# A change to a kernel

A Trainium2 kernel in Tile. Each change is traced through the code before it is run; then its result is given, and at the end why.

## The inputs

From the reference program:

~~~python
D_MODEL = 1024
BATCH = 1
SEQ = 1024
DEPTH = 1
CHUNK = 64
N_MEM = 256
NORM_EPS = 1e-6
RW_HEAD = 64
RW_HEADS = D_MODEL // RW_HEAD
RW_WIDTH = RW_HEADS * RW_HEAD
RW_DECAY_RANK = 64
RW_ICLR_RANK = 64
RW_GATE_RANK = 160
RW_LN_EPS = 64e-5
RW_COLS = 3 * RW_WIDTH + RW_DECAY_RANK + RW_ICLR_RANK + RW_GATE_RANK
RW_SPLITS = (RW_WIDTH, 2 * RW_WIDTH, 3 * RW_WIDTH,
             3 * RW_WIDTH + RW_DECAY_RANK,
             3 * RW_WIDTH + RW_DECAY_RANK + RW_ICLR_RANK)
HG_KEY = 128
HG_HEADS = D_MODEL // HG_KEY
HG_VAL = D_MODEL // HG_HEADS
HG_WIDTH = HG_HEADS * HG_KEY
HG_VWIDTH = HG_HEADS * HG_VAL
HG_COLS = 2 * HG_WIDTH + 2 * HG_VWIDTH
HG_SPLITS = (HG_WIDTH, 2 * HG_WIDTH, 2 * HG_WIDTH + HG_VWIDTH)
GATE_COLS = 2 * D_MODEL
IN_COLS = RW_COLS + HG_COLS + GATE_COLS
XA_HEADS = 4
XA_HEAD = D_MODEL // XA_HEADS
D_FF = ((8 * D_MODEL + 3 * 256 - 1) // (3 * 256)) * 256
kernel_name = 'rwkv7_hgrn2_griffin_merge_block'
_drawn_inputs = setup_inputs
def setup_inputs(seed: int = 0) -> dict:
    key = jax.random.key(seed)
    ks = iter(jax.random.split(key, 32))
    L, D = DEPTH, D_MODEL
    def nrm(shape, scale):
        return scale * jax.random.normal(next(ks), shape, jnp.float32)
    def gain(shape):
        return 1.0 + nrm(shape, 0.02)
    return {
        'x': nrm((BATCH, SEQ, D), 1.0),
        'mem': nrm((BATCH, N_MEM, D), 1.0),
        'norm_mix_g': gain((L, D)),
        'w_in': nrm((L, D, IN_COLS), D ** -0.5),
        'rw_mu': jax.random.uniform(next(ks), (L, RW_COLS), jnp.float32),
        'rw_w0': -1.0 + nrm((L, RW_WIDTH), 0.5),
        'rw_w2': nrm((L, RW_DECAY_RANK, RW_WIDTH), 0.5 * RW_DECAY_RANK ** -0.5),
        'rw_a0': nrm((L, RW_WIDTH), 0.1),
        'rw_a2': nrm((L, RW_ICLR_RANK, RW_WIDTH), 0.5 * RW_ICLR_RANK ** -0.5),
        'rw_g2': nrm((L, RW_GATE_RANK, RW_WIDTH), RW_GATE_RANK ** -0.5),
        'rw_k_k': 0.85 + nrm((L, RW_WIDTH), 0.02),
        'rw_k_a': gain((L, RW_WIDTH)),
        'rw_r_k': nrm((L, RW_HEADS, RW_HEAD), 0.1),
        'rw_ln_w': gain((L, RW_WIDTH)),
        'rw_ln_b': nrm((L, RW_WIDTH), 0.02),
        'hg_lb_logits': nrm((L + 1, HG_WIDTH), 0.5),
        'hg_norm_g': gain((L, HG_VAL)),
        'w_out': nrm((L, D, D), D ** -0.5),
        'norm_xa_g': gain((L, D)),
        'norm_mem_g': gain((L, D)),
        'xa_wq': nrm((L, D, D), D ** -0.5),
        'xa_wk': nrm((L, D, D), D ** -0.5),
        'xa_wv': nrm((L, D, D), D ** -0.5),
        'xa_wo': nrm((L, D, D), D ** -0.5),
        'norm_ffn_g': gain((L, D)),
        'ffn_w1': nrm((L, D, D_FF), D ** -0.5),
        'ffn_w3': nrm((L, D, D_FF), D ** -0.5),
        'ffn_w2': nrm((L, D_FF, D), D_FF ** -0.5),
        'norm_final_g': gain((D,)),
    }
def setup_inputs(seed=0):
    import zlib
    import numpy as np
    out = dict(_drawn_inputs(seed))
    spreads = {}
    factors = {'norm_mix_g': 3.561,
     'rw_w2': 2.93,
     'rw_a0': 3.72,
     'rw_k_k': 64.0,
     'rw_k_a': 8.0,
     'rw_ln_w': 64.0,
     'rw_ln_b': 64.0,
     'hg_lb_logits': 2.853,
     'hg_norm_g': 21.666,
     'norm_xa_g': 8.0,
     'norm_mem_g': 8.0,
     'norm_ffn_g': 22.387,
     'norm_final_g': 7.475}
    for name, (base, spread) in spreads.items():
        noise = np.random.default_rng([zlib.crc32(name.encode()), seed]).standard_normal(out[name].shape)
        drawn = base * np.exp(spread * noise) if base else spread * noise
        out[name] = __import__('jax').numpy.asarray(drawn.astype(out[name].dtype))
    for name, factor in factors.items():
        out[name] = (out[name] * factor).astype(out[name].dtype)
    return out
~~~

## The kernel

This version passes the check below. Parts that the changes do not touch are left out, as marked.

~~~python
import math
from contextlib import ExitStack
import concourse.bass as bass
import concourse.tile as tile
from concourse import mybir
from concourse.masks import make_identity
from concourse._compat import with_exitstack
F32 = mybir.dt.float32
F32R = mybir.dt.float32r
AF = mybir.ActivationFunctionType
ALU = mybir.AluOpType
AX = mybir.AxisListType
PSUM = bass.MemoryType.PSUM
DRAM = bass.MemoryType.DRAM
P = 128
D = 1024
S = 1024
KT = D // P
HALF = 512
# ... lines 20 to 25 left out
HGC = 4096
class Pace:
    QUEUES = (("tensor", "PE"), ("scalar", "ACT"), ("vector", "DVE"), ("gpsimd", "POOL"), ("sync", "SP"))
    def __init__(self):
        self.free = {name: 0.0 for _, name in self.QUEUES}
        self.done, self.read, self.used, self.place = {}, {}, {}, {}
        self.held = set()
# ... lines 33 to 39 left out
            def tile(self, shape, dtype, **kw):
                t = pool.tile(shape, dtype, **kw)
                b = kw.get("bufs", bufs)
                ring = pace.rings.setdefault((name, kw.get("tag", kw["name"])), (b, []))[1]
                if len(ring) >= b:
                    pace.place[t.name] = pace.used.get(ring[-b], 0.0)
                ring.append(t.name)
                return t
# ... lines 48 to 53 left out
    def scratch(self, pool, shape, tag, bufs):
        return pool.tile(shape, F32, tag=tag, name=tag, bufs=bufs)
# ... lines 56 to 58 left out
    def drop(self, *ts):
        for t in ts:
            self.held.remove(t.name)
# ... lines 62 to 66 left out
    def switches(self, func):
        return func is not None and func != self.table
# ... lines 69 to 85 left out
    def note(self, e, op, a, kw):
# ... lines 87 to 89 left out
        start = max([self.free[e], self.place.get(aps[0].name, 0.0)] + [self.done.get(x.name, 0.0) for x in aps[1:]])
        late = 0.1
        if op == "dma_start":
# ... lines 93 to 97 left out
            self.landings.append(self.dma + 1.1)
            late = self.landings[-1] - start - took
        elif e == "PE":
            took, late = self.matmul(aps, op), 0.25
        elif e == "ACT":
# ... lines 103 to 107 left out
        elif e == "DVE":
# ... lines 109 to 112 left out
        elif e == "POOL":
            if kw.get("op") == ALU.pow:
                took = self.port(e, start, 0.47 + 0.156 * n, False)
            elif op == "memset":
# ... lines 117 to 120 left out
        self.free[e] = end = start + took
# ... lines 122 to 127 left out
    def port(self, e, start, took, keeps):
# ... lines 129 to 132 left out
        if keeps:
            self.shared[e].append((start, start + took))
        return took
    def matmul(self, aps, op):
        left, right = (aps[2], aps[1]) if op == "transpose" else (aps[1], aps[2])
        cols = math.prod(right.shape[1:])
        rows, outs = (next(t for t in (32, 64, 128) if t >= n) for n in (right.shape[0], math.prod(left.shape[1:])))
# ... lines 140 to 148 left out
def tile_trunk(ctx, tc, x, mem, norm_mix_g, w_in, rw_mu, rw_w0, rw_w2, rw_a0, rw_a2, rw_g2,
               rw_k_k, rw_k_a, rw_r_k, rw_ln_w, rw_ln_b, hg_lb_logits, hg_norm_g, w_out,
               norm_xa_g, norm_mem_g, xa_wq, xa_wk, xa_wv, xa_wo,
# ... lines 152 to 169 left out
    def load_vectors(pool):
# ... lines 171 to 175 left out
        at = 0
        for name, src, n in (("mu", rw_mu[0], RWC), ("w0", rw_w0[0], D), ("a0", rw_a0[0], D), ("kk", rw_k_k[0], D),
                             ("ka", rw_k_a[0], D), ("rk", rw_r_k[0].rearrange("h k -> (h k)"), D),
                             ("lb0", hg_lb_logits[0], D), ("lb1", hg_lb_logits[1], D), ("xa", norm_xa_g[0], D),
                             ("ffn", norm_ffn_g[0], D), ("mem", norm_mem_g[0], D)):
            VI[name] = at
            r = n // P
            nc.sync.dma_start(out=rows[at:at + r, :], in_=src[0:r * P].rearrange("(r c) -> r c", c=P))
            at += r
            if n % P:
                for a in range(3):
                    nc.sync.dma_start(out=rows[at:at + 1, 32 * a:32 * a + 32], in_=src[r * P:n].unsqueeze(0))
                at += 1
    def vectors(rows, psp):
# ... lines 190 to 197 left out
        nc.vector.tensor_tensor(lbm[:, 1, :], lg0, lbm[:, 0, :], op=ALU.subtract)
        nc.vector.tensor_tensor(lbm[:, 2, :], lg1, lbm[:, 0, :], op=ALU.subtract)
# ... lines 200 to 224 left out
    def split(hi, lo, src, hi_eng="act", lo_eng="pool"):
        if hi_eng == "act":
            nc.scalar.activation(hi, src, AF.Copy)
        else:
            nc.vector.tensor_copy(hi, src)
        e = nc.gpsimd if lo_eng == "pool" else nc.vector
        e.tensor_tensor(lo, src, hi.bitcast(F32), op=ALU.subtract)
    def load_split(pool, src, k0, n, hi, lo, step, bufs, alt=False, **eng):
        s3 = src.rearrange("(k p) c -> p k c", p=P)
        kt = s3.shape[1]
        for k in range(0, kt, step):
            raw = pool.tile([P, step, n], F32, tag="wraw", name="wraw", bufs=bufs)
            nc.sync.dma_start(out=raw, in_=s3[:, k:k + step, :])
            if alt:
                eng = dict(lo_eng=("pool", "dve")[k // step % 2])
            split(hi[:, k0 + k:k0 + k + step, :], lo[:, k0 + k:k0 + k + step, :], raw, **eng)
    def mm3(ps, ah, al, bh, bl, first, last):
        nc.tensor.matmul(ps, ah, bh, start=first, stop=False)
        nc.tensor.matmul(ps, ah, bl, start=False, stop=False)
        nc.tensor.matmul(ps, al, bh, start=False, stop=last)
    def normalize(src, pool, junk=None):
        n = len(src)
        ss = pool.tile([P, 3, 8], F32, tag="ss", name="ss", bufs=2)
        if junk is None:
            junk = pool.tile([P, D], mybir.dt.bfloat16, tag="junk", name="junk", bufs=1)
        for i in range(n):
            nc.scalar.activation(junk, src[i], AF.Square, accum_out=ss[:, 0, i:i + 1])
        rstd(ss[:, 2, 0:n], ss[:, 0, 0:n], ss[:, 1, 0:n], n, 1.0 / D, EPS)
        for i in range(n):
            nc.vector.tensor_scalar(src[i], src[i], ss[:, 2, i:i + 1], None, op0=ALU.mult)
    def transpose_split(src, g, hi, lo, tsl, psp, tag="tr", k0=0, kn=KT):
        n = len(src)
        for k in range(k0, k0 + kn):
            pt = psp.tile([P, HALF], F32, tag=tag, name="pt")
            for i in range(n):
                nc.tensor.transpose(pt[:, i * P:(i + 1) * P], src[i][:, k * P:(k + 1) * P], ident)
            h, l, pt = hi[:, k - k0, tsl], lo[:, k - k0, tsl], pt[:, 0:n * P]
            if g is None:
                nc.scalar.activation(h, pt, AF.Copy)
                nc.vector.tensor_tensor(l, pt, h.bitcast(F32), op=ALU.subtract)
            else:
                nc.scalar.activation(h, pt, AF.Copy, scale=vc(g, k))
                nc.vector.scalar_tensor_tensor(l, pt, vc(g, k), h.bitcast(F32), op0=ALU.mult, op1=ALU.subtract)
    def load_tokens(pool, src, t0, n):
        ts4 = []
        for i in range(t0, t0 + n):
            t = pool.tile([P, D], F32, tag="h", name="tok")
            nc.sync.dma_start(out=t, in_=src[i * P:(i + 1) * P, :])
            ts4.append(t)
        return ts4
    def scratch(name, shape):
        return dram.tile(shape, F32, name=name)
    yd = scratch("y_d", [KT, NHALF, P, HALF])
    ard = scratch("ar_d", [8, NHALF, P, 8, P])
    bkd = scratch("bk_d", [8, NHALF, P, 8, P])
    vd_ = scratch("v_d", [S, D])
    zd = scratch("z_d", [2, S // P, P, HALF])
    gd = scratch("g_d", [KT, NHALF, P, HALF])
    yad = scratch("ya_d", [S, D])
    sad = scratch("sa_d", [KT, NHALF, P, HALF])
    sbd = scratch("sb_d", [KT, NHALF, P, HALF])
# ... lines 286 to 292 stand in the diff
    uh = upool.tile([P, KT, S], F32R, name="uh")
    ul = upool.tile([P, KT, S], F32R, name="ul")
    eLall = upool.tile([P, 8, NHALF, 8], F32, name="eLall")
    wpool = mix.enter_context(tpool(name="w_in", bufs=2))
    def load_w(col, n=P):
        hi = wpool.tile([P, KT, P], F32R, tag="whi", name="whi")
        lo = wpool.tile([P, KT, P], F32R, tag="wlo", name="wlo")
        load_split(wpool, w_in[0, :, col:col + n], 0, n, hi[:, :, 0:n], lo[:, :, 0:n], 4, 2, alt=True)
        return hi, lo
    U8 = mybir.dt.uint8
    C = 128
    rst = const.tile([P, HALF], mybir.dt.bfloat16, name="rst128")
    gnc = const.tile([P, 1], F32, name="gnc")
    mk = {h: const.tile([P, P], U8, name=f"mk{h}") for h in (0, 4)}
    def hgrn_constants(pool):
        nc.gpsimd.memset(rst, 1.0)
        nc.gpsimd.memset(rst.rearrange("p (c t) -> p c t", t=C)[:, :, 0:1], 0.0)
        nc.sync.dma_start(out=gnc, in_=hg_norm_g[0].unsqueeze(1))
        same = {}
        for m in (1, 8, 4):
            d = same[m] = pool.tile([P, P], F32, name=f"same{m}")
            nc.gpsimd.memset(d, 1.0)
# ... lines 315 to 325 left out
        nc.vector.tensor_tensor(diff, same[8], same[4], op=ALU.subtract)
        nc.vector.tensor_tensor(mk[4], diff, same[1], op=ALU.mult)
        nc.vector.tensor_tensor(diff, same[4], same[8], op=ALU.subtract)
        nc.vector.tensor_scalar(diff, diff, 1.0, None, op0=ALU.add)
        nc.vector.tensor_tensor(mk[0], diff, same[1], op=ALU.mult)
    def project_fm(pool, w, h, n=P, tag="proj"):
        ps = pool.tile([P, HALF], F32, tag=tag, name="pproj")
        sl = slice(h * HALF, (h + 1) * HALF)
        for k in range(KT):
            mm3(ps[0:n, :], w[0][:, k, 0:n], w[1][:, k, 0:n], uh[:, k, sl], ul[:, k, sl], k == 0, k == KT - 1)
        return ps
    def project_tm(ps, w, i):
        ts_ = slice(i * P, (i + 1) * P)
        for k in range(KT):
            mm3(ps, uh[:, k, ts_], ul[:, k, ts_], w[0][:, k, :], w[1][:, k, :], k == 0, k == KT - 1)
    def rw_prep(rctx):
        cp = rctx.enter_context(tpool(name="rp_c", bufs=1))
        fp = rctx.enter_context(tpool(name="rp_f", bufs=2))
        pp = rctx.enter_context(tpool(name="rp_p", bufs=3, space=PSUM))
        pz = rctx.enter_context(tpool(name="rp_z", bufs=3, space=PSUM))
        pt_ = rctx.enter_context(tpool(name="rp_t", bufs=1, space=PSUM))
        def shifted(dst, w, mui, h, carry, n=P):
            ps = project_fm(pp, w, h, n)
# ... lines 349 to 353 left out
            nc.scalar.activation(m[0:n, 1:HALF + 1], ps[0:n], AF.Copy, scale=vc("mu", mui)[0:n])
# ... lines 355 to 358 left out
        rst64 = cp.tile([P, HALF], mybir.dt.bfloat16, name="rst64")
        nc.gpsimd.memset(rst64, 1.0)
        nc.gpsimd.memset(rst64.rearrange("p (c t) -> p c t", t=64)[:, :, 0:1], 0.0)
        lw = cp.tile([P, S], F32R, tag="xh", name="lw")
        la = cp.tile([P, S], F32R, tag="xl", name="la")
        LR = ((lw, slice(0, 64), slice(64, 128)), (la, slice(64, 128), slice(0, 64)))
        cl = cp.tile([P, 3], F32, name="cl")
        def lora(w, h):
# ... lines 367 to 371 left out
            for t, own, other in LR:
                split(t[own, sl], low[own, :], lo_x[own, :])
                nc.sync.dma_start(out=t[other, sl].bitcast(F32), in_=low[own, :].bitcast(F32))
        cols = [c for j in range(D // P) for c in (D + j * P, j * P, 2 * D + j * P)] + [3 * D + 128]
        ahead, tiles = [], {}
        def column():
            if cols:
                ahead.append(load_w(cols.pop(0)))
            return ahead.pop(0)
        def tile_inputs(j):
            w2r = fp.tile([P, 2, P], F32, tag="w2r", name="w2r", bufs=1)
            for n, w2 in enumerate((rw_w2, rw_a2)):
# ... lines 384 to 387 left out
            nc.scalar.activation(w2h, w2r, AF.Copy)
            for n, (_, own, _) in enumerate(LR):
                nc.gpsimd.tensor_tensor(w2l[own, :], w2r[own, n, :], w2h[own, n, :].bitcast(F32), op=ALU.subtract)
# ... lines 391 to 395 left out
            for n, mui in enumerate((8 + j, j, 16 + j)):
                if j == n == 0:
                    ahead.append(load_w(cols.pop(0)))
# ... lines 399 to 404 left out
        def factors(j, h):
# ... lines 406 to 412 left out
            for n, (dst, bias) in enumerate(((sg, "w0"), (aa, "a0"))):
                t, own, _ = LR[n]
                ps = pz.tile([P, HALF], F32, tag="z", name="pza")
                nc.tensor.matmul(ps, w2h[:, n, :], t[:, sl], start=True, stop=False)
                nc.tensor.matmul(ps, w2l[own, :], t[own, sl], start=False, stop=True)
# ... lines 418 to 432 left out
            AR = fp.tile([P, 8, 3, 64], F32, tag="AR", name="AR")
# ... lines 434 to 436 left out
            nc.gpsimd.tensor_tensor(AR[:, :, 1, :], c8(r), E[:, :, 1:65], op=ALU.mult)
            for hh in range(2):
                hs = slice(64 * hh, 64 * hh + 64)
                nc.vector.tensor_tensor(AR[hs, :, 2 * hh, :], c8(ka)[hs], E[hs, :, 0:64], op=ALU.mult)
                nc.sync.dma_start(out=ard[j, h, hs, :, :],
                                  in_=AR[hs, :, hh:hh + 2, :].rearrange("p c a t -> p c (a t)"))
# ... lines 443 to 465 left out
            nc.scalar.activation(Vt, pv, AF.Copy)
# ... lines 467 to 476 left out
        with tpool(name="a0", bufs=2) as a0:
            flat = lambda t: t.rearrange("p c t -> p (c t)")
            bk = [flat(fp.tile([P, 8, P], F32, tag="BK", name="tok")) for _ in range(2)]
            ar = [fp.tile([P, 8, 3, 64], F32, tag="AR", name="tok").rearrange("p c a t -> p (c a t)")[:, 0:D]
                  for _ in range(2)]
            vz = [flat(fp.tile([P, 2, HALF], F32, tag="VZ", name="tok")) for _ in range(2)]
            xs = bk + ar + [a0.tile([P, D], F32, tag="h", name="tok") for _ in range(2)] + \
                [cp.tile([P, S], F32, tag="yh", name="tok"), vz[0]]
# ... lines 485 to 490 left out
            gm, rows = next(lv)
            normalize(xs[0:2], a0, junk)
            normalize(xs[2:4], a0, junk)
            w = load_w(3 * D)
            load_x(4, 5, 6, 7)
            next(inputs)
            next(lv, None)
# ... lines 498 to 505 left out
            next(inputs)
            lora(w, 1)
            ms = [flat(fp.tile([P, 8, P], F32, tag="BK", name="tok")) for _ in range(NMT)]
# ... lines 509 to 511 left out
            for n in range(2):
                m = [a0.tile([P, 4, NM], F32R, tag="h", name="mTs") for _ in range(2)]
                transpose_split(ms, "mem", *m, slice(0, NM), pz, "z", k0=4 * n, kn=4)
# ... lines 515 to 517 left out
        consts = hgrn_constants(cp)
# ... lines 519 to 536 left out
        w3 = tuple(wpool.tile([P, KT, P], F32R, tag=tg, name=tg) for tg in ("whi", "wlo"))
# ... lines 538 to 540 left out
        def gate_weights(c):
            cs = slice(c * HALF, (c + 1) * HALF)
            raw = fp.tile([P, HALF], F32, tag="k", name="g2r", bufs=4)
# ... lines 544 to 547 left out
            raw = fp.tile([P, HALF], F32, tag="k", name="g2r", bufs=4)
# ... lines 549 to 578 left out
                    ps = pp.tile([P, HALF], F32, tag="proj", name="pg")
# ... lines 580 to 582 left out
                        gt = fp.tile([P, 2, HALF], F32, tag=("AR", "VZ")[jj % 2], name="gt")
# ... lines 584 to 610 left out
    def mixing(mctx):
        pace = Pace()
        gp = pace.pool(mctx, tpool, name="hg_f", bufs=1)
        jp = pace.pool(mctx, tpool, name="rc_j", bufs=2)
        cp = pace.pool(mctx, tpool, name="mx_c", bufs=1)
# ... lines 616 to 619 left out
        pp = pace.pool(mctx, tpool, name="mx_pp", bufs=2, space=PSUM)
        ph = pace.pool(mctx, tpool, name="mx_ph", bufs=1, space=PSUM)
        wp = pace.wrap(wpool, "w_in", 2)
# ... lines 623 to 633 left out
        pk = cp.tile([P, 4, 16], U8, name="pk")
# ... lines 635 to 641 left out
        at = 0
        procs = []
        locks, flags = set(), set()
        SLOTS = 8
        def on(engine, *tiles, first=0, room=(), over=(), cond=None, func=None, prio=0.0):
            return engine, tiles, first, room, cond, func, prio, over
        def pe(*tiles, **kw):
            return on("PE", *tiles, **kw)
        def start(gen):
            p = [gen, None, len(started)]
            started.append(p)
            procs.append(p)
            resume(p)
# ... lines 655 to 659 left out
        def due(p):
            _, tiles, first, room, cond, _, _, over = p[1]
# ... lines 662 to 665 left out
        def lock(name):
            return lambda: name not in locks
        def either(took=0.7):
            d, g = pace.free["DVE"] + took, pace.free["POOL"] + 1.2 * took
            return nc.vector if d <= g else nc.gpsimd
# ... lines 671 to 679 left out
        NJ = 2 * (S // P)
        PERIOD = 41
        steps = [0] * (NJ + 2)
# ... lines 683 to 696 left out
        def job(n):
# ... lines 698 to 700 left out
            AR = ARs[n % 2]
# ... lines 702 to 709 left out
            for b, c4 in enumerate((slice(0, 4), slice(4, 8))):
                yield pe(BK, AR, first=PERIOD * n, room=W2,
                         cond=lambda: n < 1 or ((n < 2 or (steps[n - 2] >= 6 and ("py", n - 2) in flags)) and ("Ad", n - 1) in flags))
# ... lines 713 to 833 left out
            Z = states[n]
# ... lines 835 to 928 left out
        def values(n, i, j0):
            yield on("SP", room=((jp, "Z", 1),), cond=lambda: n < 2 or steps[n - 2] >= 6)
            Z = states[n] = jp.tile([P, 8, 2, 64], F32, tag="Z", name="Z")
# ... lines 932 to 949 left out
        def merge(j, h):
# ... lines 951 to 954 left out
            else:
                tags, pool = ("zb", "msa", "msb"), fp
                yield on("SP", yad, sad, sbd, prio=1, room=tuple((fp, t, 1) for t in tags),
                         cond=lambda: not {"merge", "zb"} & locks)
# ... lines 959 to 989 left out
        room = lambda tag, n=1: ((gp, tag, n),)
        act = nc.scalar.activation
        NU = KT
        hstate = {}
        cs = [slice(c * C, (c + 1) * C) for c in range(4)]
        X = [{} for _ in range(NU)]
        def ev_k(j, h, ps):
# ... lines 997 to 1004 left out
        def ev_q(j, h, ps):
# ... lines 1006 to 1013 left out
        def ev_s(j, h, ps):
# ... lines 1015 to 1021 left out
        def ev_g(j, h, ps):
# ... lines 1023 to 1030 left out
        def ev(name):
            def f(j, h, ps):
                yield on("ACT", ps, prio=-1, room=room("td"))
                t = X[j][name, h] = TD(name)
                act(t, ps, AF.Copy)
                pace.drop(ps)
                flags.add((name, j, h))
            return f
        def logs(j):
            yield on("ACT", func=AF.Ln, cond=lambda: ("k", j, 0) in flags and ("k", j, 1) in flags)
# ... lines 1041 to 1049 left out
        def ivt(j):
            yield pe(cond=lambda: ("it", j, 0) in flags and hstate.get("done", 0) >= NHALF * j)
            iv = X[j]["iv"] = gp.tile([P, 8, P], F32, tag="iv", name="iv")
            for h in range(NHALF):
                yield pe(cond=lambda: ("it", j, h) in flags)
                it = X[j]["it", h]
                yield pe(it, room=W1)
                pt = pace.hold(pw.tile([P, 4, P], F32, tag="w", name="piv"))
                for i in range(4):
                    nc.tensor.transpose(pt[:, i, :], it[:, i * P:(i + 1) * P], ident)
                pace.drop(it)
                yield on("ACT", pt, prio=-1)
                act(iv[:, 4 * h:4 * h + 4, :], pt, AF.Copy)
                pace.drop(pt)
                flags.add(("iv", j, h))
        def ev_sa(j, h, ps):
            yield on("SP", room=room("td", 2))
# ... lines 1067 to 1074 left out
            yield on("SP", t)
            spill(j, h, "s", t)
        mT = []
        def memory():
            yield on("SP", room=((jp, "SR", 2), (jp, "BKT", 2)), cond=lambda: steps[NJ - 1] >= 6)
            for tag in ("SR", "BKT"):
                mT.extend(jp.tile([P, 4, NM], F32R, tag=tag, name="mT") for _ in range(2))
            for n, t in enumerate(mT):
                nc.sync.dma_start(out=t.bitcast(F32).rearrange("p k t -> p (k t)"), in_=md[n // 2, n % 2])
            flags.add("mem")
        def ev_key(j, _, ps):
            tags = (("Se", "R"), ("TD", "UD"))[j % 2]
            yield on("DVE", ps, room=[(fp, t, 1) for t in tags], prio=-1)
            hi, lo = (fp.tile([P, NM], F32R, tag=t, name=f"key{n}") for n, t in enumerate(tags))
            nc.vector.tensor_copy(hi, ps[:, 0:NM])
            nc.vector.tensor_tensor(lo, ps[:, 0:NM], hi.bitcast(F32), op=ALU.subtract)
            pace.drop(ps)
            yield on("SP", lo)
            for n, t in enumerate((hi, lo)):
                nc.sync.dma_start(out=kd[n, :, j, :], in_=t.bitcast(F32))
        def level(j, h, hh, M):
# ... lines 1096 to 1102 left out
            either().tensor_tensor(m3[:, :, 0:hh], ref, b3[:, :, 0:hh], op=ALU.subtract)
            either().tensor_tensor(m3[:, :, hh:], b3[:, :, hh:], ref, op=ALU.subtract)
# ... lines 1105 to 1107 left out
            either().tensor_tensor(m3[:, :, 0:hh], m3[:, :, 0:hh], k3[:, :, 0:hh], op=ALU.mult)
            either().tensor_tensor(m3[:, :, hh:], m3[:, :, hh:], q3[:, :, hh:], op=ALU.mult)
            flags.add(("m", j, h, hh))
        def blocks(j, h, M):
# ... lines 1112 to 1115 left out
            nc.vector.tensor_tensor(d.rearrange("p (n t) -> p n t", t=4), b4,
                                    b4[:, :, 1:2].to_broadcast([P, HALF // 4, 4]), op=ALU.subtract)
# ... lines 1118 to 1123 left out
            either(1.0).tensor_tensor(qb, qb, q, op=ALU.mult)
            yield on("POOL", kb, k)
            either(1.0).tensor_tensor(kb, kb, k, op=ALU.mult)
            flags.add(("m", j, h, 0))
        def state(j, h, M):
# ... lines 1129 to 1138 left out
            either(1.0).tensor_tensor(M["qe"], q, eb, op=ALU.mult)
            pace.drop(eb)
            yield on("DVE", kh, k)
            either(1.0).tensor_tensor(kh, kh, k, op=ALU.mult)
# ... lines 1143 to 1149 left out
            act(khT, pkh, AF.Copy)
            pace.drop(pkh)
            yield pe(cond=lambda: ("iv", j, h) in flags)
# ... lines 1153 to 1160 left out
            for c in range(nS):
                Sn = gp.tile([P, C], F32, tag="S", name="Sh", bufs=5)
                if S0[-1] is None:
# ... lines 1164 to 1166 left out
                S0.append(Sn)
# ... lines 1168 to 1170 left out
        def hgrn(j, h):
            yield pe(cond=lambda: hstate.get("done", 0) == NHALF * j + h
# ... lines 1173 to 1178 left out
            yield pe(cond=lambda: ("m", j, h, 0) in flags)
# ... lines 1180 to 1187 left out
            for hh in (8, 16, 32, 64):
                yield pe(cond=lambda: ("m", j, h, hh) in flags)
# ... lines 1190 to 1201 left out
            yield pe(cond=lambda: ("m", j, h, 4) in flags)
            yield pe(M[4], room=W1)
            flags.add(("free", j, h))
# ... lines 1205 to 1211 left out
            yield pe(cond=lambda: "S" in M and (j + h == 0 or ("yn", j, h) in flags))
            S0, qe, iv = M["S"], M["qe"], X[j]["iv"]
            yield pe(sc, qe, iv, *[s for s in S0[0:4] if s is not None])
            po = ph.tile([P, 4, C], F32, tag="o", name="poh")
            for c in range(4):
                nc.tensor.matmul(po[:, c, :], sc[:, c, :], iv[:, 4 * h + c, :], start=True, stop=S0[c] is None)
                if S0[c] is not None:
# ... lines 1219 to 1221 left out
            yield on("ACT", po)
            for c in range(4):
                junk = gp.tile([P, C], mybir.dt.bfloat16, tag="junkh", name="junkh")
                act(junk, po[:, c, :], AF.Square, accum_out=st[:, 0, c:c + 1])
            yield on("DVE", st)
            nc.vector.tensor_scalar(st[:, 1, :], st[:, 0, :], 1.0 / C, EPS, op0=ALU.mult, op1=ALU.add)
            yield on("POOL", st)
            nc.gpsimd.tensor_tensor(st[:, 2, :], st[:, 1, :], nhalf[:, 0:4], op=ALU.pow)
            yield on("DVE", st)
            y = gp.tile([P, 4, C], F32, tag="yn", name="yn")
            nc.vector.tensor_tensor(y, po, st[:, 2, :].unsqueeze(2).to_broadcast([P, 4, C]), op=ALU.mult)
            yield pe(cond=lambda: ("sb", j, h) in flags)
            yield pe(y, room=W1)
            pt = pace.hold(pw.tile([P, 4, C], F32, tag="w", name="pyb"))
            for c in range(4):
                nc.tensor.transpose(pt[:, c, :], y[:, c, :], ident)
            flags.add(("yn", j + h, 1 - h))
            sb = X[j]["sb", h]
            yield on("DVE", pt, sb, prio=-1)
            nc.vector.scalar_tensor_tensor(sb, pt.rearrange("p c t -> p (c t)"), gnc, sb, op0=ALU.mult, op1=ALU.mult)
            pace.drop(pt)
            yield on("SP", sb)
            spill(j, h, "b", sb)
            flags.add(("out", j, h))
        units, sets, slots, begin = [], [], [], []
        for j in range(NU):
# ... lines 1248 to 1254 stand in the diff
            if c == len(begin):
                begin.append(len(slots))
            step = KT // SLOTS if h is not None else 2
            slots += [(u, k, k + step) for k in range(0, KT, step)]
        total = len(slots)
        W = {}
# ... lines 1261 to 1283 stand in the diff
            if at == total:
                return False
            u, k0, k1 = slots[at]
            c, j, h, f = units[u]
            if c not in W:
                return False
            w = W[c]
            if k0 == 0:
                room = pace.space(pp, "proj", 1)
# ... lines 1293 to 1299 stand in the diff
                if h is None:
                    ps, b = running[:, 0:NM], [t[:, k % 4, :] for t in mT[k // 4::2]]
                else:
                    ps, b = running, [t[:, k, h * HALF:(h + 1) * HALF] for t in (uh, ul)]
                for n, (x, y) in enumerate(((0, 0), (1, 0), (0, 1))):
                    nc.tensor.matmul(ps, w[x][:, k, :], b[y], start=k + n == 0, stop=k + n == KT + 1)
            at += 1
            if k1 == KT:
                start(f(j, h, running))
            return True
# ... lines 1310 to 1316 stand in the diff
            start(memory())
            for j in range(NU):
                start(logs(j))
                start(ivt(j))
                for h in range(NHALF):
                    start(hgrn(j, h))
            stuck = since = 0
            while procs or at < total:
                now = pace.free["PE"]
                moved = False
                idle = set()
                while True:
                    e = min((e for e in ("SP", "ACT", "DVE", "POOL") if e not in idle and pace.free[e] <= now + LEAD),
                            key=pace.free.get, default=None)
                    if e is None:
                        break
                    c = [(d + 2 * p[1][6] + (1.3 if e == "ACT" and pace.switches(p[1][5]) else 0.0), p[2], p)
                         for p in procs if p[1][0] == e for d in (due(p),) if d is not None and d <= now + 0.1]
                    if c:
                        resume(min(c)[2])
                        moved, idle = True, set()
                    else:
                        idle.add(e)
                c = [(d + 2 * p[1][6], p[2], p) for p in procs if p[1][0] == "PE" for d in (due(p),)
                     if d is not None and d <= now]
# ... lines 1342 to 1344 left out
                elif project():
                    since, moved = since + 1, True
                elif c:
                    resume(min(c)[2])
                    since, moved = 0, True
                if not moved:
                    pace.free["PE"] = now + 0.1
# ... lines 1352 to 1358 left out
    h1d = dram.tile([S, D], F32, name="h1_d")
    h2d = dram.tile([S, D], F32, name="h2_d")
    FF = ffn_w1.shape[2]
    FT = FF // P
    HF, HK = FT // 2, KT // 2
    early_d = scratch("early_d", [2, HK, P, HALF])
    ssq = const.tile([P, 4, 4], F32, name="ssq")
    act1 = ctx.enter_context(tpool(name="act1", bufs=1))
    def act(pool):
        return tuple(pool.tile([P, KT, HALF], F32R, tag=n, name=n) for n in ("ah", "al"))
    def attention_block(xctx):
        wp = xctx.enter_context(tpool(name="xa_w", bufs=6))
# ... lines 1371 to 1377 left out
        pt_ = xctx.enter_context(tpool(name="xa_t", bufs=2, space=PSUM))
        pp = xctx.enter_context(tpool(name="xa_p", bufs=3, space=PSUM))
        px = xctx.enter_context(tpool(name="xa_x", bufs=3, space=PSUM))
        W = 256
        def load_w(src, col, lo_eng=None, queue=nc.sync):
            s3 = src[0, :, col:col + W].rearrange("(k p) c -> p k c", p=P)
            w = []
            for k in range(0, KT, 2):
                raw = rp.tile([P, 2, W], F32, tag="wraw", name="wraw")
                queue.dma_start(out=raw, in_=s3[:, k:k + 2, :])
                hi, lo = (wp.tile([P, 2, W], F32R, tag=n, name=n) for n in ("whi", "wlo"))
                split(hi, lo, raw, lo_eng=lo_eng or ("pool", "dve")[k // 2 % 2])
                w += [(hi[:, n, :], lo[:, n, :]) for n in range(2)]
            return w
        Kh = kp.tile([P, KT, NM], F32R, name="Kh")
        Kl = kp.tile([P, KT, NM], F32R, name="Kl")
        Vh = vp.tile([P, NMT, D], F32R, name="Vh")
        Vl = vp.tile([P, NMT, D], F32R, name="Vl")
        mT = [act1.tile([P, 2, 4, NM], F32R, tag=n, name="mT") for n in ("ah", "al")]
        with tc.high_priority(4000):
            w0 = load_w(xa_wv, 0, "pool", nc.scalar)
            for e in range(2):
# ... lines 1400 to 1405 stand in the diff
                for k in range(KT):
                    mm3(ps[:, t, :], *(m[:, k // 4, k % 4, t * P:(t + 1) * P] for m in mT), *w[k], k == 0, k == KT - 1)
            h = Vh[:, :, c * W:(c + 1) * W]
# ... lines 1409 to 1415 stand in the diff
                ww = load_w(w, c * W)
                for i2 in range(2 * halves.start, 2 * halves.stop):
                    if c == 0:
                        hs += load_tokens(hp, src, 2 * i2, 2)
                    ps = pp.tile([P, 2, W], F32, tag="proj", name="pw")
                    for n in range(2):
                        i = 2 * i2 + n
                        ah, al = a[i // 4]
                        ts_ = slice((i % 4) * P, (i % 4 + 1) * P)
                        for k in range(KT):
                            mm3(ps[:, n, :], ah[:, k, ts_], al[:, k, ts_], *ww[k], k == 0, k == KT - 1)
                    for n in range(2):
                        o = hs[2 * i2 + n - 4 * halves.start][:, c * W:(c + 1) * W]
                        nc.vector.tensor_tensor(o, ps[:, n, :], o, op=ALU.add)
                        if ss is not None:
                            junk = sp.tile([P, D], mybir.dt.bfloat16, tag="junk", name="junkw", bufs=1)[:, 0:W]
                            nc.scalar.activation(junk, o, AF.Square, accum_out=ss[:, 2 * i2 + n - 4 * halves.start, c:c + 1])
                    if c > 1 or c == 1 and i2 % 2:
                        next(beside, None)
            return hs
        def early_blocks(hs, hi, lo):
            sums = act2.tile([P, KT, HALF], F32, tag="ah", name="sums")
            for k in range(HK):
                pts = []
                for kk in (k, k + HK):
                    pts.append(pt_.tile([P, HALF], F32, tag="tr", name="pt"))
# ... lines 1442 to 1444 left out
                h, l, g = hi[:, k, :], lo[:, k, :], vc("ffn", k + HK)
                nc.scalar.activation(b12, pts[0], AF.Copy, scale=vc("ffn", k))
                nc.scalar.activation(h, pts[1], AF.Copy, scale=g)
                nc.vector.scalar_tensor_tensor(s1, pts[1], g, b12, op0=ALU.mult, op1=ALU.add)
                nc.vector.scalar_tensor_tensor(l, pts[1], g, h.bitcast(F32), op0=ALU.mult, op1=ALU.subtract)
                split(hi[:, k + HK, :], lo[:, k + HK, :], s1)
# ... lines 1451 to 1455 left out
        for h in range(NHALF):
            a = act((act0, act1)[h])
            for k in range(KT):
                raw = hp.tile([P, HALF], F32, tag="h", name="yraw")
                nc.sync.dma_start(out=raw, in_=yd[k, h])
                split(a[0][:, k, :], a[1][:, k, :], raw, lo_eng="pool" if k % 2 else "dve")
            yT.append(a)
        hs = add_project(yT, w_out, x[0], range(NHALF))
        xaT = []
        for h in range(NHALF):
# ... lines 1466 to 1470 left out
            xaT.append(a)
        oT = []
        HD = 256
        def weights(h, hd):
            w = load_w(xa_wq, hd * HD)
            qh = hp.tile([P, 2, HALF], F32R, tag="h", name="qh")
            ql = hp.tile([P, 2, HALF], F32R, tag="h", name="ql")
            for t in range(2):
                ps = pp.tile([P, HALF], F32, tag="proj", name="pq")
                for k in range(KT):
                    mm3(ps, w[k][0][:, t * P:(t + 1) * P], w[k][1][:, t * P:(t + 1) * P],
                        xaT[h][0][:, k, :], xaT[h][1][:, k, :], k == 0, k == KT - 1)
                nc.scalar.activation(qh[:, t, :], ps, AF.Copy)
                nc.vector.tensor_tensor(ql[:, t, :], ps, qh[:, t, :].bitcast(F32), op=ALU.subtract)
                yield
            p = hp.tile([P, 4, NM], F32, tag="h", name="p")
            st = sp.tile([P, 3, 4], F32, tag="sm", name="sm")
            for i2 in range(2):
                ps = px.tile([P, 2, NM], F32, tag="x", name="psc")
                for n in range(2):
                    ts_ = slice((2 * i2 + n) * P, (2 * i2 + n + 1) * P)
                    for t in range(2):
                        mm3(ps[:, n, :], qh[:, t, ts_], ql[:, t, ts_], Kh[:, 2 * hd + t, :], Kl[:, 2 * hd + t, :],
                            t == 0, t == 1)
                mx = st[:, 0, 2 * i2:2 * i2 + 2]
                nc.vector.tensor_reduce(mx.unsqueeze(2), ps, axis=AX.X, op=ALU.max)
                nc.vector.tensor_scalar(mx, mx, -1.0 / 16, None, op0=ALU.mult)
                for n in range(2):
                    i = 2 * i2 + n
                    nc.scalar.activation(p[:, i, :], ps[:, n, :], AF.Exp, scale=1.0 / 16, bias=st[:, 0, i:i + 1],
                                         accum_out=st[:, 1, i:i + 1])
            nc.vector.reciprocal(st[:, 2, :], st[:, 1, :])
            for i in range(4):
                nc.vector.tensor_scalar(p[:, i, :], p[:, i, :], st[:, 2, i:i + 1], None, op0=ALU.mult)
            yield p
        def attended(o, hd, p):
            pTh = hp.tile([P, NMT, HALF], F32R, tag="h", name="pTh")
            pTl = hp.tile([P, NMT, HALF], F32R, tag="h", name="pTl")
            for mt in range(NMT):
# ... lines 1510 to 1512 left out
                nc.scalar.activation(pTh[:, mt, :], pt, AF.Copy)
                nc.vector.tensor_tensor(pTl[:, mt, :], pt, pTh[:, mt, :].bitcast(F32), op=ALU.subtract)
            yield
            for t in range(2):
                ps = px.tile([P, HALF], F32, tag="x", name="po")
                fs = slice(hd * HD + t * P, hd * HD + (t + 1) * P)
                for mt in range(NMT):
                    mm3(ps, Vh[:, mt, fs], Vl[:, mt, fs], pTh[:, mt, :], pTl[:, mt, :], mt == 0, mt == NMT - 1)
                oh = o[0][:, 2 * hd + t, :]
                nc.scalar.activation(oh, ps, AF.Copy)
                nc.vector.tensor_tensor(o[1][:, 2 * hd + t, :], ps, oh.bitcast(F32), op=ALU.subtract)
        prev = None
        for h in range(NHALF):
            for hd in range(D // HD):
                wt = weights(h, hd)
                next(wt)
                if prev:
                    next(prev)
                next(wt)
                if prev:
                    next(prev, None)
                if hd == 0:
                    oT.append(act((act2, act0)[h]))
                prev = attended(oT[h], hd, next(wt))
        for _ in prev:
# ... lines 1538 to 1551 left out
    wp = ctx.enter_context(tpool(name="f_w", bufs=1))
    pp = ctx.enter_context(tpool(name="f_p", bufs=8, space=PSUM))
    hd = scratch("hid_d", [FT, NHALF, P, HALF])
    def raw(src, k, c, kn, cn):
        t = wp.tile([P, kn, cn], F32, tag="wraw", name="wraw", bufs=10)
        nc.sync.dma_start(out=t, in_=src[0, k * P:(k + kn) * P, c:c + cn].rearrange("(k p) c -> p k c", p=P))
        return t
    def operand(t, name):
        if isinstance(t, tuple):
            return t
        hi, lo = (wp.tile(list(t.shape), F32R, tag=n, name=n + name, bufs=7) for n in ("wh", "wl"))
        split(hi, lo, t)
        return hi, lo
    def psum(name):
        return pp.tile([P, HALF], F32, tag="p", name=name)
    def product(name, a, b):
        ps = psum(name)
        for k in range(HK):
            mm3(ps, a[0][:, k, :], a[1][:, k, :], *b[k], k == 0, k == HK - 1)
        return ps
    def blocks():
        return [[fp.tile([P, HALF], F32, tag=t, name=f"h{t}", bufs=4 if t == "s" else 2) for t in ts] for ts in (("u2", "u3"), ("c", "s"))
                for _ in range(2)]
    B = {n: [(fa[0][:, k, :], fa[1][:, k, :]) for k in range(e, e + HK)] for n, e in (("B22", 0), ("S1", HK))}
    tt = nc.vector.tensor_tensor
    def late_blocks():
        hn = [[ring.tile([P, HALF], F32, tag="tl", name="hn") for _ in range(2)] for _ in range(4)]
        b12, s1 = ([ring.tile([P, HALF], F32, tag="th", name=n) for _ in range(HK)] for n in ("b12", "s1"))
# ... lines 1580 to 1584 left out
        rstd(ss[:, 3, 0:4], ss[:, 0, 0:4], ss[:, 2, 0:4], 4, 1.0 / D, EPS)
# ... lines 1586 to 1593 left out
        th, tl = ({n: [ring.tile([P, HALF], F32R, tag=t, name=t[1] + n) for _ in range(HK)] for n in names}
# ... lines 1595 to 1598 left out
        for k in range(HK):
            pts = []
            for c in range(2):
                pts.append(psum("pth"))
                for i in range(4):
                    nc.tensor.transpose(pts[c][:, i * P:(i + 1) * P], hn[i][c][:, k * P:(k + 1) * P], ident)
            for n, c in (("B11", 0), ("B21", 1)):
                nc.scalar.activation(th[n][k], pts[c], AF.Copy, scale=vc("ffn", k + c * HK))
                stt(tl[n][k], pts[c], vc("ffn", k + c * HK), th[n][k].bitcast(F32), op0=ALU.mult, op1=ALU.subtract)
            t = {n: fp.tile([P, HALF], F32, tag=g, name=f"f{n}") for n, g in (("S3", "u3"), ("S2", "u2"), ("S4", "c"))}
            stt(t["S3"], pts[0], vc("ffn", k), b12[k], op0=ALU.mult, op1=ALU.subtract)
            stt(t["S2"], pts[0], vc("ffn", k), s1[k], op0=ALU.mult, op1=ALU.subtract)
# ... lines 1611 to 1625 left out
    def weights(f):
        return [[raw(w, k, (f + e) * P, HK, P) for e in (0, HF) for k in (0, HK)] for w in WS]
    def early_operands(A):
        T1, T4 = [], []
        for a11, a12, a21, a22 in A:
            tt(a21, a21, a11, op=ALU.subtract)
            T1.append(operand(a21, "T1"))
        for a11, a12, a21, a22 in A:
            tt(a22, a21, a22, op=ALU.subtract)
            tt(a12, a22, a12, op=ALU.add)
            T4.append(operand(a12, "T4"))
        return T1, T4
    def early_products(f, T1, T4):
        for name, T, b in (("P5", T1, "S1"), ("P4", T4, "B22")):
            for n in range(2):
                t = kept[f, name, n] = fp.tile([P, HALF], F32, tag="kept", name=name, bufs=8)
                nc.scalar.activation(t, product(name, T[n], B[b]), AF.Copy)
    def products(f, A):
        U2, U3, P7, T1 = [], [], [], []
        for n in range(2):
            ps = product("P1", operand(A[n][0], "11"), B["B11"])
            U2.append(fp.tile([P, HALF], F32, tag="u2", name="U2"))
# ... lines 1648 to 1654 left out
        for a11, a12, a21, a22 in A:
            T1.append(wp.tile([P, HK, P], F32, tag="wraw", name="T1", bufs=10))
# ... lines 1657 to 1663 left out
        for n in range(2):
            ps = product("P6", operand(A[n][0], "T2"), B["S2"])
            U3.append(fp.tile([P, HALF], F32, tag="u3", name="U3"))
# ... lines 1667 to 1697 left out
    ILAST = 3
    for h in range(NHALF):
# ... lines 1700 to 1715 left out
        for c in range(2):
# ... lines 1717 to 1719 left out
            for n, f in enumerate(order):
                w2.append(operand(raw(ffn_w2, f, c * HALF, 1, HALF), "2"))
                if n < FT - ILAST:
                    steps = [(i, n) for i in range(4)]
                elif n == FT - 1:
                    steps = [(i, g) for i in range(4) for g in range(FT - ILAST, FT)]
                else:
                    steps = []
# ... lines 1728 to 1759 left out
def kernel(**inputs):
# ... lines 1761 to 1767 left out
    for name in _INS:
        a = _np.ascontiguousarray(inputs[name])
        arrays[f"in_{name}_dram"] = a
        args.append(nc.dram_tensor(f"in_{name}_dram", a.shape, _mybir.dt.from_np(a.dtype), kind="ExternalInput").ap())
# ... lines 1772 to 1776 left out
~~~

## The check

Each version is built for the chip and then run in the instruction-level simulator with its race detector on. The run must end, and the outputs must be finite and agree with the reference within bounds. A version can fail by a data race, a semaphore race, a deadlock, NaN or inf, wrong values, a read of memory that it has not written, or a refusal by the build. The simulator fills memory that was never written with NaN and refuses most reads of bytes that still belong to an earlier tile. Tile gives a tile its slot at its first write; tiles of one tag take their slots in the order in which the code first writes them, while other ready work may be reordered; a deadlock over slots is found when the kernel is built.

## Change 1, to the kernel above

~~~diff
--- before.py
+++ after.py
@@ -286,7 +286,8 @@
     NM = mem.shape[1]
     NMT = NM // P
     md = scratch("m_d", [2, 2, P, 4 * NM])
-    kd = scratch("k_d", [2, P, KT, NM])
+    KEYS = 4
+    kd = scratch("k_d", [2, P, KEYS, NM])
     tok3 = lambda ap, h, c0, n: ap[h * HALF:(h + 1) * HALF, c0:c0 + n].rearrange("(i p) f -> p i f", p=P)
     mix = ctx.enter_context(ExitStack())
     upool = mix.enter_context(tpool(name="upool", bufs=1))
@@ -1248,7 +1249,8 @@
             for col, f in ((D, ev_k), (0, ev_q), (2 * D, ev("it")), (3 * D, ev_s), (HGC + D, ev_g), (HGC, ev_sa)):
                 sets.append((w_in, RWC + col + j * P))
                 units += [(len(sets) - 1, j, h, f) for h in range(NHALF)]
-        for j in range(KT):
+        NW = len(sets)
+        for j in range(KEYS):
             sets.append((xa_wk, j * P))
             units.append((len(sets) - 1, j, None, ev_key))
         for u, (c, j, h, f) in enumerate(units):
@@ -1261,23 +1263,36 @@
         def weights(c):
             src, col = sets[c]
             s3 = src[0, :, col:col + P].rearrange("(k p) c -> p k c", p=P)
-            yield on("SP", prio=-2, room=((wp, "wraw", 2),), cond=lock("raw"))
-            locks.add("raw")
-            raws = []
+            key = c >= NW
+            if key:
+                yield on("SP", prio=-2, room=((jp, "Z", 1),), cond=lambda: steps[NJ - 1] >= 6)
+                raw = jp.tile([P, KT, P], F32, tag="Z", name="wraw")
+                nc.sync.dma_start(out=raw, in_=s3)
+                raws = [raw[:, 0:4, :], raw[:, 4:8, :]]
+                room, free = ((cp, f"AR{c % 2}", 1),), 0 if c < NW + 2 else begin[c - 1]
+            else:
+                yield on("SP", prio=-2, room=((wp, "wraw", 2),), cond=lock("raw"))
+                locks.add("raw")
+                raws = []
+                for k in (0, 4):
+                    raws.append(wp.tile([P, 4, P], F32, tag="wraw", name="wraw", bufs=2))
+                    nc.sync.dma_start(out=raws[-1], in_=s3[:, k:k + 4, :])
+                room, free = ((wp, "whi", 1), (wp, "wlo", 1)), 0 if c < 1 else begin[c - 1]
             for k in (0, 4):
-                raws.append(wp.tile([P, 4, P], F32, tag="wraw", name="wraw", bufs=2))
-                nc.sync.dma_start(out=raws[-1], in_=s3[:, k:k + 4, :])
-            for k in (0, 4):
-                yield on("ACT", raws[k // 4], prio=-2, room=((wp, "whi", 1), (wp, "wlo", 1)) if k == 0 else (),
-                         cond=lambda: c < 1 or at >= begin[c - 1])
-                if k == 0:
+                yield on("ACT", raws[k // 4], prio=-2, room=room if k == 0 else (), first=free)
+                if k == 0 and key:
+                    t = cp.tile([P, 2, KT, P], F32R, tag=f"AR{c % 2}", name="wkey")
+                    hi, lo = t[:, 0], t[:, 1]
+                elif k == 0:
                     hi = wp.tile([P, KT, P], F32R, tag="whi", name="whi")
                     lo = wp.tile([P, KT, P], F32R, tag="wlo", name="wlo")
                 act(hi[:, k:k + 4, :], raws[k // 4], AF.Copy)
                 yield on("POOL", hi, prio=-2)
-                nc.gpsimd.tensor_tensor(lo[:, k:k + 4, :], raws[k // 4], hi[:, k:k + 4, :].bitcast(F32), op=ALU.subtract)
+                e = either() if key else nc.gpsimd
+                e.tensor_tensor(lo[:, k:k + 4, :], raws[k // 4], hi[:, k:k + 4, :].bitcast(F32), op=ALU.subtract)
             W[c] = hi, lo
-            locks.remove("raw")
+            if not key:
+                locks.remove("raw")
         running = None
         def project():
             nonlocal at, running
@@ -1293,7 +1308,7 @@
                 if room is None or max(pace.ready(t) for t in w) > now or room > now or \
                         h is None and ("mem" not in flags or max(pace.ready(t) for t in mT) > now):
                     return False
-                if at == begin[c] and c + 2 < len(sets):
+                if at == begin[c] and (c + 2 < NW or NW + 2 <= c + 2 < len(sets)):
                     start(weights(c + 2))
                 running = pace.hold(pp.tile([P, HALF], F32, tag="proj", name="pproj"))
             for k in range(k0, k1):
@@ -1310,7 +1325,7 @@
         LEAD = 0.4
         RUN = 3
         with tc.manual_schedule(engines=ORDERED):
-            for c in range(2):
+            for c in (0, 1, NW, NW + 1):
                 start(weights(c))
             for n in range(NJ):
                 start(job(n))
@@ -1400,6 +1415,16 @@
                 nc.scalar.dma_start(out=mT[e].bitcast(F32).rearrange("p n k t -> p n (k t)"),
                                     in_=md[e].rearrange("n p t -> p n t"))
         for c in range(D // W):
+            if 2 * c >= KEYS:
+                w = load_w(xa_wk, c * W)
+                for t in range(2):
+                    ps = pp.tile([P, HALF], F32, tag="proj", name="pk")
+                    for k in range(KT):
+                        mm3(ps[:, 0:NM], w[k][0][:, t * P:(t + 1) * P], w[k][1][:, t * P:(t + 1) * P],
+                            *(m[:, k // 4, k % 4, :] for m in mT), k == 0, k == KT - 1)
+                    h = Kh[:, 2 * c + t, :]
+                    nc.scalar.activation(h, ps[:, 0:NM], AF.Copy)
+                    nc.vector.tensor_tensor(Kl[:, 2 * c + t, :], ps[:, 0:NM], h.bitcast(F32), op=ALU.subtract)
             w = load_w(xa_wv, c * W) if c else w0
             ps = pp.tile([P, NMT, W], F32, tag="proj", name="pvv")
             for t in range(NMT):
@@ -1409,7 +1434,7 @@
             nc.scalar.activation(h, ps, AF.Copy)
             nc.vector.tensor_tensor(Vl[:, :, c * W:(c + 1) * W], ps, h.bitcast(F32), op=ALU.subtract)
         for n, t in enumerate((Kh, Kl)):
-            nc.sync.dma_start(out=t.bitcast(F32), in_=kd[n])
+            nc.sync.dma_start(out=t[:, 0:KEYS, :].bitcast(F32), in_=kd[n])
         def add_project(a, w, src, halves, ss=None, beside=iter(())):
             hs = []
             for c in range(D // W):
~~~

### Trace

1. Hunks in order.
- `kd` shrinks from `[2, P, 8, 256]` to `[2, P, 4, 256]`, with `KEYS = 4`.
- `NW = len(sets)` = 8 × 6 = 48. Key sets are 48..51.
- `weights(c)`: for keys, a `[P, 8, 128]` raw tile in `jp` tag "Z" and `wkey` `[P, 2, 8, 128]` F32R in `cp` tag `AR{c % 2}`. The `cond` on `at` becomes `first=free`. For keys the low part goes to `either()`. The lock "raw" covers non-keys only.
- `project()` starts `weights(c + 2)` under a new condition.
- Initial starts are 0, 1, 48, 49.
- `attention_block` computes key tiles 4..7 into `Kh`/`Kl` with `pp` tag "proj".
- The final load covers only `t[:, 0:KEYS, :]`.

2. Is every set started exactly once? At c = 0..45, `c + 2 < NW` starts 2..47. At c = 46 and 47, c + 2 is 48 and 49, which meets neither arm, and both were started up front. At c = 48 and 49, `50 <= c + 2 < 52` starts 50 and 51. At c = 50, 52 is not below `len(sets)`. All 52 entries of `W` get filled once.

3. Slot counts. A non-key unit has step `KT // SLOTS` = 1, so 8 slots, and a set has 16. `begin[c]` = 16c up to `begin[48]` = 768. Key units have step 2, so 4 slots: `begin[49]` = 772, 776, 780, and total = 784.

4. `first=free` against the old `cond`. The comparison in `due` is left out. The name `first` is unpacked there and `job` uses it as `first=PERIOD * n`, with 41 × 15 = 615 inside the slot range, so it is a threshold on `at`. Non-key c writes `whi` (2 buffers), reusing the slot of set c − 2, at `at >= begin[c - 1]`. By then all matmuls of set c − 2 are written, as `at += 1` follows them. Can the threshold block for ever? `weights(c)` starts at `begin[c - 2]`, and reaching `begin[c - 1]` needs only `W[c - 2]`. If the comparison were strict, reaching one slot more needs `W[c - 1]`, which precedes c. The exception is c = 1 with free = `begin[0]` = 0, where the default `first=0` has to pass at `at` = 0 for any process to run. The passed value is also fixed per generator, so no late binding arises.

5. Tag "Z" in `jp`, 2 buffers. `Z` is `[P, 8, 2, 64]` F32 = 4096 bytes, and raw is 8 × 128 × 4 = 4096 bytes, so the slot does not grow. Raw 48 and 49 are created once `steps[NJ - 1] >= 6`. They take the slots of `states[14]` and `states[15]`. Do the old tiles have readers after that point? `values` uses the same test for the same reuse: `n < 2 or steps[n - 2] >= 6` releases the Z slot of job n − 2. So step 6 marks the last written use of a job's Z. Job 14 reaching step 6 before job 15 depends on the state chain inside `job`, whose lines are left out. The `room=((jp, "Z", 1),)` entry also stands guard. `memory()` gates its reuse of `SR` and `BKT` on the identical condition.

6. Raw 50 and 51 reuse the slots of raw 48 and 49. `weights(50)` starts at `begin[48]`, after `project` passed `if c not in W: return False`, so both halves of raw 48 are already read in program order. `weights(51)` starts at `begin[49]` with `W[49]` set. The DMA's write-after-read wait falls on ACT and Pool/DVE instructions written earlier, so no cycle forms.

7. Tags `AR0`/`AR1` in `cp`, 1 buffer. `job` has `AR = ARs[n % 2]`. The creation of `ARs` is left out, including its tag and shape. If the tags match, `wkey` 48 takes the slot of AR0 (last user job 14) and 49 that of AR1 (last user job 15). `wkey` is created only after the SP step, hence after `steps[15] >= 6`. Is `AR` read after step 6 of the last job? Such a read would stall the release. The lines that decide this, 713 to 928, are left out. The printed use of AR is at the head of the job, `yield pe(BK, AR, ...)`, and its reuse by job n is gated on `steps[n - 2] >= 6 and ("py", n - 2) in flags`. The new gate lacks the "py" flag. Whether "py" concerns AR or another tile such as a PSUM accumulator is not printed. This stays an open risk with no printed failure.

8. Space. `wkey` is 2 × 8 × 128 × 4 = 8192 bytes per partition. The slot is sized to the largest tile of the tag. If the AR tiles are 4096 or 6144 bytes, growth is 4 to 8 KiB. If the tags are new, it is 16 KiB. The total of the mixing phase cannot be formed from the printed pools, so a space refusal is possible and not shown.

9. `wkey` 50 reuses the slot of 48, with free = `begin[49]` = 772. The four slots 768..771 of unit 48 are then all written. `wkey` 51 waits for `begin[50]` = 776, after unit 49. Reaching 776 needs `W[49]` only, and 780 needs `W[50]`. The ACT copy waits on matmuls written earlier, which closes the reuse.

10. Operands. `hi = t[:, 0]` and `lo = t[:, 1]` are each `[P, 8, 128]`, and both k = 0 and k = 4 write `[:, k:k + 4, :]` before `W[c]` is set. `either()` returns VectorE or GpSimd, and all operands are SBUF. `split` already writes F32R low parts from both engines. Both SBUF inputs start at partition 0, so the two-quadrant VectorE hang in the Trainium skill, "VectorE: DVE Perf Modes", does not apply. The lock is added and removed on the non-key path only.

11. `kd`. `ev_key` writes `kd[n, :, j, :]` for j = 0..3 and n = 0, 1, which fills it. The final load moves `[P, 4, 256]` to `t[:, 0:4, :]`, float32 on both sides through `bitcast`, so no cast on the SP queue.

12. New key projection. `2 * c >= 4` holds for c = 2, 3, giving tiles 4, 5, 6, 7. For c = 2, t = 1: columns 512 + 128..255 = 640..767 = tile 5 × 128, matching `sets.append((xa_wk, j * P))`. `mT` is `[ah, al]`, loaded from `md[e]` with index n = k // 4, agreeing with `memory()`, where `md[n // 2, n % 2]` and `mT[k // 4::2]` give hi then lo. `mm3(ps, wh, wl, mh, ml)` forms wh·mh + wh·ml + wl·mh, the same three products as `project`. The output is `[128, 256]`, half a bank, with `start` at k = 0. ACT and DVE read the bank in dependency order through `h`.

13. Weight slots in `xa_w`, 6 buffers, 4 tiles per `load_w`. The order is w0, V1, K2, V2, K3, V3. Each set's matmuls are written before the next `load_w`, so at most 4 are needed live. `w0` is used at c = 0, before `w` is reassigned. `Kh[:, 4:8]` from engines and `Kh[:, 0:4]` from DMA are disjoint, and both precede `weights(h, hd)`.

14. Weighing. The start logic, indices, `kd` coverage and new projection all close on printed lines. What remains is unprinted: SBUF growth from `wkey`, then reuse of the AR and Z slots at `steps[NJ - 1] >= 6`. The riskiest new access is the ACT write into `wkey` under tag `AR{c % 2}`. Its guards are `cond=lambda: steps[NJ - 1] >= 6` and the `room` entry on that tag. No printed line forces a fault, so the forecast is a pass, with a space refusal or a slot deadlock as the residual risks.

Verdict before the run: it passes the check (chance of passing: 64 in 100).

### Result

The version passed the check.

## Why change 1 passed

A near version deadlocked:

~~~text
DeadlockException: Deadlock detected!
Tile wraw_15659 (needed by I-15660, InstDMACopy from kernel.py::76) is waiting for a slot of tag 'Z' of pool 'rc_j' (bufs=2); all of that tag's slots are held by wraw_15396, wraw_15545.
If the tiles on a line above must be live at the same time, raise bufs= for their tag or give some of them another tag.
  line 1805, in kernel: with _tile.TileContext(nc) as tc:
~~~

From that version to this one (the hunks that bear on the fault; 5 others are left out):

~~~diff
--- before.py
+++ after.py
@@ -1274,5 +1264,5 @@
             src, col = sets[c]
             s3 = src[0, :, col:col + P].rearrange("(k p) c -> p k c", p=P)
-            key = src is xa_wk
+            key = c >= NW
             if key:
                 yield on("SP", prio=-2, room=((jp, "Z", 1),), cond=lambda: steps[NJ - 1] >= 6)
@@ -1287,14 +1278,13 @@
                     raws.append(wp.tile([P, 4, P], F32, tag="wraw", name="wraw", bufs=2))
                     nc.sync.dma_start(out=raws[-1], in_=s3[:, k:k + 4, :])
-            free = 0 if before[c] is None else begin[before[c] + 1]
-            room = ((wp, "whi", 1), (wp, "wlo", 1)) if home[c] == "w" else ((cp, home[c], 1),)
+                room, free = ((wp, "whi", 1), (wp, "wlo", 1)), 0 if c < 1 else begin[c - 1]
             for k in (0, 4):
                 yield on("ACT", raws[k // 4], prio=-2, room=room if k == 0 else (), first=free)
-                if k == 0 and home[c] == "w":
+                if k == 0 and key:
+                    t = cp.tile([P, 2, KT, P], F32R, tag=f"AR{c % 2}", name="wkey")
+                    hi, lo = t[:, 0], t[:, 1]
+                elif k == 0:
                     hi = wp.tile([P, KT, P], F32R, tag="whi", name="whi")
                     lo = wp.tile([P, KT, P], F32R, tag="wlo", name="wlo")
-                elif k == 0:
-                    t = cp.tile([P, 2, KT, P], F32R, tag=home[c], name="wkey")
-                    hi, lo = t[:, 0], t[:, 1]
                 act(hi[:, k:k + 4, :], raws[k // 4], AF.Copy)
                 yield on("POOL", hi, prio=-2)
@@ -1319,9 +1309,6 @@
                         h is None and ("mem" not in flags or max(pace.ready(t) for t in mT) > now):
                     return False
-                if at == begin[c]:
-                    more = [c for c in range(len(sets)) if sets[c][0] is w_in and c not in asked]
-                    if more:
-                        asked.add(more[0])
-                        start(weights(more[0]))
+                if at == begin[c] and (c + 2 < NW or NW + 2 <= c + 2 < len(sets)):
+                    start(weights(c + 2))
                 running = pace.hold(pp.tile([P, HALF], F32, tag="proj", name="pproj"))
             for k in range(k0, k1):
@@ -1339,10 +1326,6 @@
         RUN = 3
         with tc.manual_schedule(engines=ORDERED):
-            asked = {0, 1}
-            for c in range(2):
+            for c in (0, 1, NW, NW + 1):
                 start(weights(c))
-            for c in range(len(sets)):
-                if sets[c][0] is xa_wk:
-                    start(weights(c))
             for n in range(NJ):
                 start(job(n))
~~~

The most fragile place is the new raw key tile in tag "Z" of `jp`, which has two slots. The rule is in the message: a tile waits for a slot while all slots of its tag are held, so a third raw DMA deadlocks if the reads that free a slot depend on work queued behind it. Writing those reads before the DMA rules that out, unless such a read first writes a tile whose own slot is freed only by work queued behind the DMA.

The start order keeps this. `for c in (0, 1, NW, NW + 1)` starts only two key generators, 48 and 49. Sets 50 and 51 start through `NW + 2 <= c + 2 < len(sets)` at `at == begin[c]`, after `if c not in W: return False` has passed. `W[c] = hi, lo` follows both reads of raw c, so those reads are already written.

The near version started every `xa_wk` generator up front, behind the same `room=((jp, "Z", 1),)` and `steps[NJ - 1] >= 6`. Those two guards were not enough: `wraw_15659` waits while `wraw_15396` and `wraw_15545` hold both slots. The message does not name the rest of the cycle. Likely a holder's ACT copy waits, through `first=free`, on projections that need SP work queued behind the blocked DMA. That build gave no program. The passing version on a chip: not run.

The trace in hindsight. Step 6 decided it: 50 and 51 start only once `W[48]` and `W[49]` are set.

Step 4, "needs only `W[c - 2]`", and step 9, "needs `W[49]` only", are false: `project` also needs room in "proj", and key units need "mem" in `flags`.

Step 5 counted the `room` entry as a guard, with `due` left out; the near version has that entry and deadlocked between raw tiles. Step 14 ranked `wkey` riskiest, while the near failure was on "Z".

Step 7 took the `cond` of `yield pe(BK, AR, ...)` as the gate on reusing AR. That line gates PE work on the tile, also needs `("Ad", n - 1) in flags`, and does not show where AR is rewritten. Steps 4, 5, 7 and 8 rested on left-out lines. The pass settles that space fits and that the AR and "Z" reuse builds and runs clean in the simulator.

To carry over. When a change moves staging tiles into a tag with two slots and starts their generators early, count how many loads can be issued before the readers of the earlier tiles are written. Find the line that holds back the third load until a holder's last read is written.
